# A change to a kernel

A Trainium2 kernel in Tile. Each change is traced through the code before it is run; then its result is given, and at the end why.

## The inputs

From the reference program:

~~~python
D_MODEL = 2048
BATCH = 1
SEQ = 512
DEPTH = 1
N_MIXERS = 2
GRID_W = 64
N_HEADS = 16
HEAD_DIM = D_MODEL // N_HEADS
WIN_H_MAX = 8
WIN_W = 16
CONV_WIDTH = 31
D_FF = 4 * D_MODEL
N_CONV_LAYERS = (DEPTH + N_MIXERS - 1) // N_MIXERS
N_NA_LAYERS = DEPTH // N_MIXERS
NORM_EPS = 1e-5
kernel_name = "hybrid_conformer_natten_encoder"
_drawn_inputs = setup_inputs
def setup_inputs(seed: int = 0) -> dict:
    key = jax.random.key(seed)
    ks = jax.random.split(key, 24)
    def nrm(k, shape, scale):
        return jax.random.normal(k, shape, jnp.float32) * scale
    d = D_MODEL
    return {
        "x": nrm(ks[0], (BATCH, SEQ, d), 1.0),
        "norm_mix_g": 1.0 + nrm(ks[1], (DEPTH, d), 0.02),
        "norm_ffn_g": 1.0 + nrm(ks[2], (DEPTH, d), 0.02),
        "final_norm_g": 1.0 + nrm(ks[3], (d,), 0.02),
        "conv_w_pw1": nrm(ks[4], (N_CONV_LAYERS, d, 2 * d), d ** -0.5),
        "conv_b_pw1": nrm(ks[5], (N_CONV_LAYERS, 2 * d), 0.02),
        "conv_w_dw": nrm(ks[6], (N_CONV_LAYERS, CONV_WIDTH, d), CONV_WIDTH ** -0.5),
        "conv_b_dw": nrm(ks[7], (N_CONV_LAYERS, d), 0.02),
        "conv_ln_g": 1.0 + nrm(ks[8], (N_CONV_LAYERS, d), 0.02),
        "conv_ln_b": nrm(ks[9], (N_CONV_LAYERS, d), 0.02),
        "conv_w_pw2": nrm(ks[10], (N_CONV_LAYERS, d, d), d ** -0.5),
        "conv_b_pw2": nrm(ks[11], (N_CONV_LAYERS, d), 0.02),
        "na_w_qkv": nrm(ks[12], (N_NA_LAYERS, d, 3 * d), d ** -0.5),
        "na_b_qkv": nrm(ks[13], (N_NA_LAYERS, 3 * d), 0.02),
        "na_rpb": nrm(ks[14], (N_NA_LAYERS, N_HEADS, 2 * WIN_H_MAX - 1, 2 * WIN_W - 1), 0.1),
        "na_w_o": nrm(ks[15], (N_NA_LAYERS, d, d), d ** -0.5),
        "na_b_o": nrm(ks[16], (N_NA_LAYERS, d), 0.02),
        "ffn_w_up": nrm(ks[17], (DEPTH, d, D_FF), d ** -0.5),
        "ffn_w_down": nrm(ks[18], (DEPTH, D_FF, d), D_FF ** -0.5),
    }
def setup_inputs(seed=0):
    import zlib
    import numpy as np
    out = dict(_drawn_inputs(seed))
    spreads = {}
    factors = {'norm_mix_g': 4.394,
     'norm_ffn_g': 3.32,
     'final_norm_g': 8.683,
     'conv_b_pw1': 4.394,
     'conv_ln_g': 4.199,
     'conv_ln_b': 4.88,
     'conv_b_pw2': 3.203,
     'conv_b_dw': 7.13}
    for name, (base, spread) in spreads.items():
        noise = np.random.default_rng([zlib.crc32(name.encode()), seed]).standard_normal(out[name].shape)
        drawn = base * np.exp(spread * noise) if base else spread * noise
        out[name] = __import__('jax').numpy.asarray(drawn.astype(out[name].dtype))
    for name, factor in factors.items():
        out[name] = (out[name] * factor).astype(out[name].dtype)
    return out
~~~

## The kernel

This version passes the check below.

~~~python
from contextlib import ExitStack
import concourse.bass as bass
import concourse.tile as tile
from concourse import mybir
from concourse.masks import make_identity
from concourse._compat import with_exitstack
F32 = mybir.dt.float32
F32R = mybir.dt.float32r
AF = mybir.ActivationFunctionType
ALU = mybir.AluOpType
PSUM = bass.MemoryType.PSUM
P = 128
T = 512
D = 2048
DFF = 8192
NK = D // P
CW = 31
HALF = CW // 2
UW = T + CW - 1
EPS = 1e-5
C_GMIX, C_GFFN, C_GFIN, C_BA, C_BG, C_BDW, C_LNG, C_LNB, C_BPW2 = (16 * i for i in range(9))
HT = T // 2
EDGE = HT + 16
POOL_TAPS = [5] * 14 + [10]
LAST_POOL, LAST_PE = (4, 4), (4, 14)
PE_TAPS = max(LAST_PE)
PRE = 2
PRO_PIECES = 2
SHIFT_FROM = 4
WARM = 16
FF_CHUNK = 1024
FIN_POOL = (3, 7)
@with_exitstack
def conformer_layer(ctx: ExitStack, tc: tile.TileContext, xT, vecs, wdw, w1, w2, wup, wdn, outT):
    nc = tc.nc
    const = ctx.enter_context(tc.tile_pool(name="const", bufs=1))
    acts = ctx.enter_context(tc.tile_pool(name="acts", bufs=1))
    wpool = ctx.enter_context(tc.tile_pool(name="wpool", bufs=4))
    pp = ctx.enter_context(tc.tile_pool(name="pp", bufs=4, space=PSUM))
    vec = const.tile([P, 144], F32, name="vec")
    wd = const.tile([P, NK, CW], F32, name="wd")
    ones = const.tile([P, P], F32, name="ones")
    nc.vector.memset(ones, 1.0)
    ident = const.tile([P, P], F32, name="ident")
    make_identity(nc, ident)
    tiny = const.tile([P, 1], F32, name="tiny")
    nc.scalar.activation(out=tiny, in_=ones[:, 0:1], func=AF.Sigmoid)
    nmean = const.tile([P, P], F32, name="nmean")
    nc.vector.memset(nmean, -1.0 / P)
    mhalf = const.tile([P, 4], F32, name="mhalf")
    nc.vector.memset(mhalf, -0.5)
    def col(base, k):
        return vec[:, base + k : base + k + 1]
    pieces = []
    w1v = w1.rearrange("(k p) (s c) -> p s k c", p=P, s=2)
    for j in range(NK):
        for k in range(0, NK, 4):
            pieces.append((w1v[:, :, k : k + 4, j * P : (j + 1) * P], [P, 2, 4, P]))
    n_p1 = len(pieces)
    def wide(w, r0, c0):
        pieces.append((w[r0 : r0 + 2 * P, c0 : c0 + 512].rearrange("(k p) c -> p k c", p=P), [P, 2, 512]))
    for g in range(4):
        for k in range(0, NK, 2):
            wide(w2, k * P, g * 512)
    for c in range(DFF // FF_CHUNK):
        for g in range(FF_CHUNK // 512):
            for k in range(0, NK, 2):
                wide(wup, k * P, c * FF_CHUNK + g * 512)
        for g in range(4):
            for k in range(0, FF_CHUNK // P, 2):
                wide(wdn, c * FF_CHUNK + k * P, g * 512)
    raws, prepped = {}, {}
    state = {"raw": 0, "prep": 0}
    def fetch(upto):
        while state["raw"] < min(upto, len(pieces)):
            i = state["raw"]
            src, shape = pieces[i]
            r = wpool.tile(shape, F32, tag="wr", name=f"wr{i}")
            if len(shape) == 4:
                for s in range(2):
                    nc.sync.dma_start(out=r[:, s], in_=src[:, s])
            else:
                nc.sync.dma_start(out=r, in_=src)
            raws[i] = r
            state["raw"] += 1
    def prep(upto):
        fetch(upto + 2)
        while state["prep"] < min(upto, len(pieces)):
            i = state["prep"]
            shape = pieces[i][1]
            r = raws.pop(i)
            hi = wpool.tile(shape, F32R, tag="wh", name=f"wh{i}")
            lo = wpool.tile(shape, F32R, tag="wl", name=f"wl{i}")
            eng = nc.gpsimd if PRO_PIECES <= i < n_p1 + 2 else nc.vector
            for sl in (slice(0, 1), slice(1, 2)) if i == 0 else (slice(0, 2),):
                nc.scalar.copy(out=hi[:, sl], in_=r[:, sl])
                eng.tensor_tensor(out=lo[:, sl], in0=r[:, sl], in1=hi[:, sl].bitcast(F32), op=ALU.subtract)
            prepped[i] = (hi, lo)
            state["prep"] += 1
    def mm3(out, wh, wl, xh, xl, start, stop, **kw):
        nc.tensor.matmul(out, lhsT=wh, rhs=xh, start=start, stop=False, **kw)
        nc.tensor.matmul(out, lhsT=wh, rhs=xl, start=False, stop=False, **kw)
        nc.tensor.matmul(out, lhsT=wl, rhs=xh, start=False, stop=stop, **kw)
    def bank(tag, name):
        return pp.tile([P, T], F32, tag=tag, name=name)
    def spread(r, name, pool, out=None):
        n = r.shape[1]
        dg = pool.tile([P, n, P], F32, tag=f"diag{n}", name=f"dg_{name}", bufs=1)
        nc.vector.tensor_tensor(
            out=dg,
            in0=ident[:, None, :].to_broadcast([P, n, P]),
            in1=r[:, :, None].to_broadcast([P, n, P]),
            op=ALU.mult,
        )
        if out is None:
            out = bank("x", f"sp_{name}")[:, 0 : n * P]
        nc.tensor.matmul(out, lhsT=ones, rhs=dg.rearrange("p a b -> p (a b)"), start=True, stop=True)
        return out
    def colsum(b, c0, parts, t0, n, first, last):
        for i, part in enumerate(parts):
            for t in range(n):
                nc.tensor.matmul(
                    b[:, c0 + t : c0 + t + 1],
                    lhsT=part[:, t0 + t * P : t0 + (t + 1) * P],
                    rhs=ones[:, 0:1],
                    start=first and i == 0 and t == 0,
                    stop=last and i == len(parts) - 1,
                    skip_group_check=True,
                )
    def rms_scale(parts, name, pool, t0=0, n=4):
        b = bank("x", f"cs_{name}")
        colsum(b, 0, parts, t0, n, True, True)
        ms = pool.tile([P, n], F32, tag=f"ms{n}", name=f"ms_{name}", bufs=2)
        nc.vector.tensor_scalar(out=ms, in0=b[:, 0:n], scalar1=1.0 / D, scalar2=EPS, op0=ALU.mult, op1=ALU.add)
        r = pool.tile([P, n], F32, tag=f"rr{n}", name=f"rr_{name}", bufs=2)
        nc.gpsimd.tensor_tensor(out=r, in0=ms, in1=mhalf[:, 0:n], op=ALU.pow)
        return spread(r, name, pool)
    p1 = ExitStack()
    ph1 = p1.enter_context(tc.tile_pool(name="ph1", bufs=2, reuse_waits="tile"))
    warm = bank("x", "warm")
    for _ in range(WARM):
        nc.tensor.matmul(warm[:, 0:P], lhsT=ones, rhs=ones, start=True, stop=True)
    xg = [ph1.tile([P, 4, T], F32, tag=f"v{g}", name=f"x{g}", bufs=1) for g in range(4)]
    def load_x(k, n):
        nc.sync.dma_start(
            out=xg[k // 4][:, k % 4 : k % 4 + n, :],
            in_=xT[k * P : (k + n) * P].rearrange("(k p) t -> p k t", p=P),
        )
    nc.scalar.dma_start(out=vec, in_=vecs)
    load_x(0, 1)
    fetch(1)
    load_x(1, 1)
    load_x(2, 2)
    load_x(4, 2)
    fetch(2)
    load_x(6, 2)
    load_x(8, 4)
    fetch(3)
    load_x(12, 4)
    fetch(4)
    nc.sync.dma_start(out=wd, in_=wdw)
    ubuf = [ph1.tile([P, UW], F32, tag=f"u{i}", name=f"u{i}", bufs=1) for i in range(3)]
    for u in ubuf:
        nc.gpsimd.memset(u[:, 0:HALF], 0.0)
        nc.gpsimd.memset(u[:, HALF + T : UW], 0.0)
    def x_of(k):
        return xg[k // 4][:, k % 4, :]
    def split_scaled(pool, tag, name, src, g):
        hi = pool.tile([P, T], F32R, tag=tag[0], name=f"{name}h", bufs=1)
        lo = pool.tile([P, T], F32R, tag=tag[1], name=f"{name}l", bufs=1)
        nc.scalar.activation(out=hi, in_=src, func=AF.Copy, scale=g)
        nc.vector.scalar_tensor_tensor(
            out=lo, in0=src, scalar=g, in1=hi.bitcast(F32), op0=ALU.mult, op1=ALU.subtract
        )
        return hi, lo
    ah, al = [None] * NK, [None] * NK
    ssp = bank("x", "ssx")
    ss = ph1.tile([P, T], F32, tag="S", name="ss", bufs=1)
    for k in range(NK):
        if k % 4 == 0:
            prep(k // 4 + 1)
        ah[k], al[k] = split_scaled(acts, (f"a{2 * k}", f"a{2 * k + 1}"), f"hx{k}", x_of(k), col(C_GMIX, k))
    for k in range(NK):
        sq = ph1.tile([P, T], F32, tag="sq", name=f"sqx{k}")
        if k % 2:
            nc.gpsimd.tensor_mul(out=sq, in0=x_of(k), in1=x_of(k))
        else:
            nc.scalar.activation(out=sq, in_=x_of(k), func=AF.Square)
        if k == 0:
            nc.vector.tensor_copy(out=ssp, in_=sq)
        else:
            nc.vector.tensor_add(out=ss if k == NK - 1 else ssp, in0=sq, in1=ssp)
    def pw1(j, t0=0, n=T, more=False):
        pa, pg = bank("mm", f"pa{j}_{t0}")[:, 0:n], bank("mm", f"pg{j}_{t0}")[:, 0:n]
        for k in range(0, NK, 4):
            i = 4 * j + k // 4
            prep(min(i + 4, n_p1))
            wh, wl = prepped[i] if more else prepped.pop(i)
            for kk in range(4):
                xh, xl = ah[k + kk][:, t0 : t0 + n], al[k + kk][:, t0 : t0 + n]
                for s, b in ((0, pa), (1, pg)):
                    mm3(b, wh[:, s, kk], wl[:, s, kk], xh, xl, k + kk == 0, k + kk == NK - 1)
        return pa, pg
    vg = [None] * 4
    box = {}
    def glu(j, pa, pg, t0=0):
        n = pa.shape[1]
        tg = ph1.tile([P, T], F32, tag="tg", name=f"tg{j}_{t0}", bufs=1)[:, 0:n]
        if j < PRE:
            nc.vector.tensor_mul(out=tg, in0=pg, in1=box["rmix"])
            pg = tg
        nc.scalar.activation(out=tg, in_=pg, func=AF.Sigmoid, bias=col(C_BG, j))
        if j == NK - 1 and t0:
            nc.scalar.activation(out=tiny, in_=tg[:, 0:1], func=AF.Silu)
        if j < PRE:
            ta = ph1.tile([P, T], F32, tag="ta", name=f"ta{j}", bufs=1)
            nc.vector.tensor_mul(out=ta, in0=pa, in1=box["rmix"])
            pa = ta
        nc.vector.scalar_tensor_tensor(
            out=ubuf[j % 3][:, HALF + t0 : HALF + t0 + n],
            in0=pa,
            scalar=col(C_BA, j),
            in1=tg,
            op0=ALU.add,
            op1=ALU.mult,
        )
    def conv(j, npool, npe=0, t0=0, n=T):
        u = ubuf[j % 3][:, t0 : t0 + n + CW - 1]
        pc = box["nkt"][:, t0 : t0 + n] if j >= SHIFT_FROM else None
        for c in range(npool):
            pm = ph1.tile([P, T], F32, tag="pm", name=f"pm{j}_{t0}_{c}", bufs=3)[:, 0:n]
            if c == 0:
                nc.scalar.activation(
                    out=pm, in_=u[:, 0:n], func=AF.Identity, scale=wd[:, j, 0:1], bias=col(C_BDW, j)
                )
            else:
                nc.scalar.activation(out=pm, in_=u[:, c : c + n], func=AF.Copy, scale=wd[:, j, c : c + 1])
            if pc is None:
                pc = pm
            else:
                pn = ph1.tile([P, T], F32, tag="pc", name=f"pc{j}_{t0}_{c}")[:, 0:n]
                nc.gpsimd.tensor_add(out=pn, in0=pc, in1=pm)
                pc = pn
        if npe:
            acce = bank("mm", f"acce{t0}")[:, 0:n]
            for i in range(npe):
                c = CW - 1 - i
                nc.tensor.matmul(acce, lhsT=box["dgw"][:, i], rhs=u[:, c : c + n], start=i == 0, stop=i == npe - 1)
        vt = ph1.tile([P, T], F32, tag="vt", name=f"vt{j}_{t0}")[:, 0:n]
        chain = [bank("x", f"acc{j}_{t0}{i}")[:, 0:n] for i in range(2)]
        end = CW - npe
        for c in range(npool, end):
            acc = chain[(c - npool) % 2]
            if c < npool + 2:
                nc.vector.tensor_scalar_mul(out=acc, in0=u[:, c : c + n], scalar1=wd[:, j, c : c + 1])
            else:
                nc.vector.scalar_tensor_tensor(
                    out=acc if c < end - 1 else vt,
                    in0=u[:, c : c + n],
                    scalar=wd[:, j, c : c + 1],
                    in1=acc,
                    op0=ALU.mult,
                    op1=ALU.add,
                )
        nc.vector.tensor_add(out=vt, in0=vt, in1=chain[(end - npool) % 2])
        if j % 4 == 0:
            vg[j // 4] = ph1.tile([P, 4, T], F32, tag=f"v{j // 4}", name=f"v{j // 4}", bufs=1)
        v = vg[j // 4][:, j % 4, t0 : t0 + n]
        if j == NK - 1:
            if npe:
                nc.vector.tensor_add(out=vt, in0=vt, in1=acce)
            nc.vector.tensor_add(out=v, in0=vt, in1=pc)
        else:
            nc.gpsimd.tensor_add(out=v, in0=vt, in1=pc)
    def shift():
        kb = bank("x", "kb")
        nc.tensor.matmul(kb, lhsT=nmean, rhs=vg[0][:, 0, :], start=True, stop=True)
        box["nkt"] = ph1.tile([P, T], F32, name="nkt", bufs=1)
        nc.scalar.copy(out=box["nkt"], in_=kb)
    def sums(j):
        v = vg[j // 4][:, j % 4, :]
        if j < SHIFT_FROM:
            nc.gpsimd.tensor_add(out=v, in0=v, in1=box["nkt"])
        sq = ph1.tile([P, T], F32, tag="sq", name=f"sq{j}")
        nc.scalar.activation(out=sq, in_=v, func=AF.Square)
        if j == 0:
            box["S"] = ph1.tile([P, T], F32, tag="S", name="S", bufs=1)
            box["Q"] = ph1.tile([P, T], F32, tag="Q", name="Q", bufs=1)
            nc.gpsimd.tensor_copy(out=box["S"], in_=v)
            nc.gpsimd.tensor_copy(out=box["Q"], in_=sq)
        else:
            nc.gpsimd.tensor_add(out=box["S"], in0=box["S"], in1=v)
            nc.gpsimd.tensor_add(out=box["Q"], in0=box["Q"], in1=sq)
    for j in range(NK - 1):
        banks = pw1(j)
        if j == 0:
            rbank = rms_scale([ss], "mix", ph1)
            box["rmix"] = ph1.tile([P, T], F32, name="rmix", bufs=1)
            nc.scalar.copy(out=box["rmix"], in_=rbank)
        if j == PRE - 1:
            for k in range(NK):
                t = ph1.tile([P, T], F32, tag="pm", name=f"xn{k}", bufs=3)
                nc.vector.tensor_mul(out=t, in0=x_of(k), in1=rbank)
                ah[k], al[k] = split_scaled(acts, (f"a{2 * k}", f"a{2 * k + 1}"), f"hn{k}", t, col(C_GMIX, k))
        glu(j, *banks)
        if j == 3:
            shift()
            for i in range(2):
                sums(i)
        if j >= 1:
            conv(j - 1, POOL_TAPS[j - 1])
            if j >= 3:
                sums(j - 1)
        if j == NK - 3:
            box["dgw"] = ph1.tile([P, PE_TAPS, P], F32, name="dgw", bufs=1)
            for i in range(PE_TAPS):
                c = CW - 1 - i
                nc.scalar.activation(out=box["dgw"][:, i], in_=ident, func=AF.Copy, scale=wd[:, NK - 1, c : c + 1])
    last = NK - 1
    halves = (0, HT)
    banks_a = pw1(last, 0, EDGE, more=True)
    conv(last - 1, POOL_TAPS[last - 1])
    sums(last - 1)
    banks_b = pw1(last, HT, HT)
    glu(last, *banks_a)
    conv(last, LAST_POOL[0], LAST_PE[0], 0, HT)
    glu(last, *(b[:, EDGE - HT : HT] for b in banks_b), EDGE)
    S, Q = box["S"], box["Q"]
    def ln_stats(h):
        t0 = halves[h]
        vlast = vg[last // 4][:, last % 4, :]
        sq = ph1.tile([P, T], F32, tag="sq", name=f"sql{h}")
        nc.scalar.activation(out=sq[:, t0 : t0 + HT], in_=vlast[:, t0 : t0 + HT], func=AF.Square)
        cb = bank("x", f"lnsum{h}")
        colsum(cb, 0, [S], t0, 2, True, False)
        colsum(cb, 2, [Q], t0, 2, False, False)
        colsum(cb, 0, [vlast], t0, 2, False, True)
        colsum(cb, 2, [sq], t0, 2, False, True)
        nmu = ph1.tile([P, 2], F32, name=f"nmu{h}", bufs=1)
        nc.vector.tensor_scalar_mul(out=nmu, in0=cb[:, 0:2], scalar1=-1.0 / D)
        m2 = ph1.tile([P, 2], F32, name=f"m2{h}", bufs=1)
        nc.vector.tensor_mul(out=m2, in0=nmu, in1=nmu)
        var = ph1.tile([P, 2], F32, name=f"var{h}", bufs=1)
        nc.vector.scalar_tensor_tensor(
            out=var, in0=cb[:, 2:4], scalar=1.0 / D, in1=m2, op0=ALU.mult, op1=ALU.subtract
        )
        nc.vector.tensor_scalar(out=var, in0=var, scalar1=0.0, scalar2=EPS, op0=ALU.max, op1=ALU.add)
        lnr = ph1.tile([P, 2], F32, name=f"lnr{h}", bufs=1)
        nc.gpsimd.tensor_tensor(out=lnr, in0=var, in1=mhalf[:, 0:2], op=ALU.pow)
        sb = bank("x", f"lnsp{h}")
        spread(nmu, f"mu{h}", ph1, sb[:, 0:HT])
        nc.scalar.copy(out=mus[:, t0 : t0 + HT], in_=sb[:, 0:HT])
        spread(lnr, f"lnr{h}", ph1, sb[:, HT:T])
        return sb[:, HT:T]
    sh, sl = [None] * NK, [None] * NK
    mus = ph1.tile([P, T], F32, tag="rmix2", name="mus", bufs=1)
    def ln(k, h, on_vector):
        tok = slice(halves[h], halves[h] + HT)
        v = vg[k // 4][:, k % 4, tok]
        t = ph1.tile([P, T], F32, tag="pc", name=f"lt{k}_{h}")[:, 0:HT]
        (nc.vector if on_vector else nc.gpsimd).tensor_add(out=t, in0=v, in1=mus[:, tok])
        t2 = ph1.tile([P, T], F32, tag="vt", name=f"lu{k}_{h}")[:, 0:HT]
        nc.vector.tensor_mul(out=t2, in0=t, in1=rstd[h])
        s = ph1.tile([P, T], F32, tag="pm", name=f"ls{k}_{h}", bufs=3)[:, 0:HT]
        nc.scalar.activation(out=s, in_=t2, func=AF.Silu, scale=col(C_LNG, k), bias=col(C_LNB, k))
        if h == 0:
            sh[k] = acts.tile([P, T], F32R, tag=f"a{2 * k}", name=f"sh{k}")
            sl[k] = acts.tile([P, T], F32R, tag=f"a{2 * k + 1}", name=f"sl{k}")
        nc.scalar.copy(out=sh[k][:, tok], in_=s)
        nc.vector.tensor_sub(out=sl[k][:, tok], in0=s, in1=sh[k][:, tok].bitcast(F32))
    rstd = [ln_stats(0)]
    conv(last, LAST_POOL[1], LAST_PE[1], HT, HT)
    prep(n_p1 + 4)
    for k in range(3):
        ln(k, 0, k < 2)
    rstd.append(ln_stats(1))
    for k in range(3, 8):
        ln(k, 0, False)
    for k in range(8):
        ln(k, 1, k < 2)
    for k in range(8, NK):
        for h in range(2):
            ln(k, h, False)
    p1.close()
    ph2 = ctx.enter_context(tc.tile_pool(name="ph2", bufs=2, reuse_waits="tile"))
    ng = {"n": 0}
    pi = {"i": n_p1}
    def group(nk, rows_hi, rows_lo, midway=None, split=0):
        tag = "mm" if ng["n"] % 2 == 0 else "x"
        n = ng["n"]
        ng["n"] += 1
        banks = [bank(tag, f"g{n}_{m}") for m in range(4)]
        i0 = pi["i"]
        pi["i"] += nk // 2
        spans = [(h * HT, HT, p) for h in range(2) for p in range(split)]
        spans += [(0, T, p) for p in range(split, nk // 2)]
        for t0, w, p in spans:
            prep(i0 + p + 3)
            if midway is not None and p == nk // 4:
                midway()
            wh, wl = prepped[i0 + p]
            tok = slice(t0, t0 + w)
            order = [(kk, m) for kk in range(2) for m in range(4)]
            if w < T:
                order = [(kk, m) for m in range(4) for kk in range(2)]
            for kk, m in order:
                k = 2 * p + kk
                c = slice(m * P, (m + 1) * P)
                mm3(
                    banks[m][:, tok],
                    wh[:, kk, c],
                    wl[:, kk, c],
                    rows_hi[k][:, tok],
                    rows_lo[k][:, tok],
                    k == 0 and t0 == 0,
                    k == nk - 1,
                    skip_group_check=split > 0,
                )
        return banks
    hT = [ph2.tile([P, 4, T], F32, tag=f"h{g}", name=f"h{g}", bufs=1) for g in range(4)]
    for g in range(4):
        nc.sync.dma_start(out=hT[g], in_=xT[g * 4 * P : (g + 1) * 4 * P].rearrange("(k p) t -> p k t", p=P))
    gh, gl = [], []
    Q2 = ph2.tile([P, T], F32, tag="Q2", name="Q2", bufs=1)
    for g in range(4):
        banks = group(NK, sh, sl, split=4 if g == 0 else 0)
        for m in range(4):
            k = 4 * g + m
            h = hT[g][:, m, :]
            nc.vector.scalar_tensor_tensor(
                out=h, in0=banks[m], scalar=col(C_BPW2, k), in1=h, op0=ALU.add, op1=ALU.add
            )
            if g < 3:
                hi, lo = split_scaled(ph2, (f"b{2 * k}", f"b{2 * k + 1}"), f"g{k}", h, col(C_GFFN, k))
            else:
                hi, lo = split_scaled(acts, (f"a{16 + 2 * m}", f"a{17 + 2 * m}"), f"g{k}", h, col(C_GFFN, k))
            gh.append(hi)
            gl.append(lo)
            sq = ph2.tile([P, T], F32, tag="sq", name=f"sqh{k}")
            nc.scalar.activation(out=sq, in_=h, func=AF.Square)
            if k == 0:
                nc.gpsimd.tensor_copy(out=Q2, in_=sq)
            else:
                nc.gpsimd.tensor_add(out=Q2, in0=Q2, in1=sq)
    r2 = const.tile([P, T], F32, name="r2")
    def ffn_scale():
        nc.scalar.copy(out=r2, in_=rms_scale([Q2], "ffn", ph2))
    n_chunks = DFF // FF_CHUNK
    kc = FF_CHUNK // P
    Q3 = ph2.tile([P, T], F32, tag="Q2", name="Q3", bufs=1)
    for c in range(n_chunks):
        zh, zl = [], []
        for g in range(kc // 4):
            banks = group(NK, gh, gl, ffn_scale if c == 0 and g == 0 else None)
            for m in range(4):
                k = 4 * g + m
                t = acts.tile([P, T], F32, tag=f"a{24 + k % 3}", name=f"zt{c}_{k}")
                nc.vector.scalar_tensor_tensor(
                    out=t, in0=banks[m], scalar=0.0, in1=r2, op0=ALU.max, op1=ALU.mult
                )
                z = acts.tile([P, T], F32, tag=f"a{27 + k % 3}", name=f"z{c}_{k}")
                nc.scalar.activation(out=z, in_=t, func=AF.Square)
                hi = acts.tile([P, T], F32R, tag=f"a{2 * k}", name=f"zh{c}_{k}")
                lo = acts.tile([P, T], F32R, tag=f"a{2 * k + 1}", name=f"zl{c}_{k}")
                nc.scalar.copy(out=hi, in_=z)
                nc.vector.tensor_sub(out=lo, in0=z, in1=hi.bitcast(F32))
                zh.append(hi)
                zl.append(lo)
        for g in range(4):
            end = c == n_chunks - 1
            tail = end and g == 3
            banks = group(kc, zh, zl, split=kc // 2 if tail else 0)
            for t0, w in ((0, HT), (HT, HT)) if tail else ((0, T),):
                tok = slice(t0, t0 + w)
                parts = [Q3]
                for m in range(4):
                    k = 4 * g + m
                    h = hT[g][:, m, tok]
                    nc.vector.tensor_add(out=h, in0=h, in1=banks[m][:, tok])
                    if end:
                        sq = ph2.tile([P, T], F32, tag=f"b{k}", name=f"sqo{k}_{t0}", bufs=1)
                        nc.scalar.activation(out=sq[:, tok], in_=h, func=AF.Square)
                        nc.scalar.activation(out=h, in_=h, func=AF.Copy, scale=col(C_GFIN, k))
                        if t0:
                            parts.append(sq)
                        elif k == 0:
                            nc.vector.tensor_copy(out=Q3[:, tok], in_=sq[:, tok])
                        else:
                            nc.vector.tensor_add(out=Q3[:, tok], in0=Q3[:, tok], in1=sq[:, tok])
                if not tail:
                    continue
                rf = rms_scale(parts, f"fin{t0}", ph2, t0, 2)
                rfs = ph2.tile([P, T], F32, tag="sq", name=f"rfs{t0}")[:, 0:HT]
                nc.scalar.copy(out=rfs, in_=rf)
                for gg in range(4):
                    for k2 in range(0, 4, 2):
                        h2 = hT[gg][:, k2 : k2 + 2, tok]
                        if 2 * gg + k2 // 2 in FIN_POOL:
                            nc.gpsimd.tensor_mul(out=h2, in0=h2, in1=rfs[:, None, :].to_broadcast([P, 2, HT]))
                        else:
                            nc.vector.tensor_mul(out=h2, in0=h2, in1=rf[:, None, :].to_broadcast([P, 2, HT]))
                    nc.sync.dma_start(
                        out=outT[4 * gg * P : 4 * (gg + 1) * P, tok].rearrange("(k p) t -> p k t", p=P),
                        in_=hT[gg][:, :, tok],
                    )
def kernel(**inputs):
    import numpy as np
    import concourse.bacc as bacc
    from concourse.bass_utils import run_bass_kernel_spmd
    a = {k: np.asarray(v) for k, v in inputs.items()}
    def cols(v):
        return v.reshape(-1, P).T
    arrays = {
        "xT": np.ascontiguousarray(a["x"][0].T),
        "vecs": np.ascontiguousarray(
            np.concatenate(
                [
                    cols(a["norm_mix_g"][0]),
                    cols(a["norm_ffn_g"][0]),
                    cols(a["final_norm_g"]),
                    cols(a["conv_b_pw1"][0]),
                    cols(a["conv_b_dw"][0]),
                    cols(a["conv_ln_g"][0]),
                    cols(a["conv_ln_b"][0]),
                    cols(a["conv_b_pw2"][0]),
                ],
                axis=1,
            )
        ),
        "wdw": np.ascontiguousarray(a["conv_w_dw"][0].reshape(CW, NK, P).transpose(2, 1, 0)),
        "w1": np.ascontiguousarray(a["conv_w_pw1"][0]),
        "w2": np.ascontiguousarray(a["conv_w_pw2"][0]),
        "wup": np.ascontiguousarray(a["ffn_w_up"][0]),
        "wdn": np.ascontiguousarray(a["ffn_w_down"][0]),
    }
    nc = bacc.Bacc("TRN2", target_bir_lowering=False, num_devices=1)
    args = [
        nc.dram_tensor(n, v.shape, mybir.dt.from_np(v.dtype), kind="ExternalInput").ap() for n, v in arrays.items()
    ]
    out = nc.dram_tensor("outT", (D, T), F32, kind="ExternalOutput").ap()
    with tile.TileContext(nc, schedule_with_timeline_sim=True) as tc:
        conformer_layer(tc, *args, out)
    r = run_bass_kernel_spmd(nc, [arrays], core_ids=[0])
    return np.ascontiguousarray(r.results[0]["outT"].T)[None]
~~~

## The check

Each version is built for the chip and then run in the instruction-level simulator with its race detector on. The run must end, and the outputs must be finite and agree with the reference within bounds. A version can fail by a data race, a semaphore race, a deadlock, NaN or inf, wrong values, a read of memory that it has not written, or a refusal by the build. The simulator fills memory that was never written with NaN and refuses most reads of bytes that still belong to an earlier tile. Tile gives a tile its slot at its first write; tiles of one tag take their slots in the order in which the code first writes them, while other ready work may be reordered; a deadlock over slots is found when the kernel is built.

## Change 1, to the kernel above

~~~diff
--- before.py
+++ after.py
@@ -25,9 +25,14 @@
 LAST_POOL, LAST_PE = (4, 4), (4, 14)
 PE_TAPS = max(LAST_PE)
 PRE = 2
-PRO_PIECES = 2
+SQ_ENG = "APAAAPAAAPAAAPAA"
+PRO_PIECES = 4
 SHIFT_FROM = 4
-WARM = 16
+WARM = 12
+X_AT = (1, 3, 6)
+PE_AT = (4, 9, 11)
+LN_FIRST = 3
+LN_AT = ((0, 2), (0, 3), (HT, 0))
 FF_CHUNK = 1024
 FIN_POOL = (3, 7)
 @with_exitstack
@@ -36,7 +41,8 @@
     const = ctx.enter_context(tc.tile_pool(name="const", bufs=1))
     acts = ctx.enter_context(tc.tile_pool(name="acts", bufs=1))
     wpool = ctx.enter_context(tc.tile_pool(name="wpool", bufs=4))
-    pp = ctx.enter_context(tc.tile_pool(name="pp", bufs=4, space=PSUM))
+    pp = ctx.enter_context(tc.tile_pool(name="pp", bufs=1, space=PSUM))
+    ctx.enter_context(tc.manual_schedule(engines={mybir.EngineType.PE}))
     vec = const.tile([P, 144], F32, name="vec")
     wd = const.tile([P, NK, CW], F32, name="wd")
     ones = const.tile([P, P], F32, name="ones")
@@ -101,9 +107,10 @@
         nc.tensor.matmul(out, lhsT=wh, rhs=xh, start=start, stop=False, **kw)
         nc.tensor.matmul(out, lhsT=wh, rhs=xl, start=False, stop=False, **kw)
         nc.tensor.matmul(out, lhsT=wl, rhs=xh, start=False, stop=stop, **kw)
+    banks_of = {"mm": 4, "x": 3, "y": 1}
     def bank(tag, name):
-        return pp.tile([P, T], F32, tag=tag, name=name)
-    def spread(r, name, pool, out=None):
+        return pp.tile([P, T], F32, tag=tag, name=name, bufs=banks_of[tag])
+    def spread(r, name, pool, out=None, tag="x"):
         n = r.shape[1]
         dg = pool.tile([P, n, P], F32, tag=f"diag{n}", name=f"dg_{name}", bufs=1)
         nc.vector.tensor_tensor(
@@ -113,7 +120,7 @@
             op=ALU.mult,
         )
         if out is None:
-            out = bank("x", f"sp_{name}")[:, 0 : n * P]
+            out = bank(tag, f"sp_{name}")[:, 0 : n * P]
         nc.tensor.matmul(out, lhsT=ones, rhs=dg.rearrange("p a b -> p (a b)"), start=True, stop=True)
         return out
     def colsum(b, c0, parts, t0, n, first, last):
@@ -127,17 +134,17 @@
                     stop=last and i == len(parts) - 1,
                     skip_group_check=True,
                 )
-    def rms_scale(parts, name, pool, t0=0, n=4):
-        b = bank("x", f"cs_{name}")
+    def rms_sum(parts, name, pool, t0=0, n=4, tag="x"):
+        b = bank(tag, f"cs_{name}")
         colsum(b, 0, parts, t0, n, True, True)
         ms = pool.tile([P, n], F32, tag=f"ms{n}", name=f"ms_{name}", bufs=2)
         nc.vector.tensor_scalar(out=ms, in0=b[:, 0:n], scalar1=1.0 / D, scalar2=EPS, op0=ALU.mult, op1=ALU.add)
         r = pool.tile([P, n], F32, tag=f"rr{n}", name=f"rr_{name}", bufs=2)
         nc.gpsimd.tensor_tensor(out=r, in0=ms, in1=mhalf[:, 0:n], op=ALU.pow)
-        return spread(r, name, pool)
+        return r
     p1 = ExitStack()
     ph1 = p1.enter_context(tc.tile_pool(name="ph1", bufs=2, reuse_waits="tile"))
-    warm = bank("x", "warm")
+    warm = bank("y", "warm")
     for _ in range(WARM):
         nc.tensor.matmul(warm[:, 0:P], lhsT=ones, rhs=ones, start=True, stop=True)
     xg = [ph1.tile([P, 4, T], F32, tag=f"v{g}", name=f"x{g}", bufs=1) for g in range(4)]
@@ -180,23 +187,25 @@
         if k % 4 == 0:
             prep(k // 4 + 1)
         ah[k], al[k] = split_scaled(acts, (f"a{2 * k}", f"a{2 * k + 1}"), f"hx{k}", x_of(k), col(C_GMIX, k))
-    for k in range(NK):
-        sq = ph1.tile([P, T], F32, tag="sq", name=f"sqx{k}")
-        if k % 2:
-            nc.gpsimd.tensor_mul(out=sq, in0=x_of(k), in1=x_of(k))
+        sq = ph1.tile([P, T], F32, tag=("sq", "vt", "pc")[k % 3], name=f"sqx{k}")
+        eng = SQ_ENG[k]
+        if eng == "A":
+            nc.scalar.activation(out=sq, in_=x_of(k), func=AF.Square)
         else:
-            nc.scalar.activation(out=sq, in_=x_of(k), func=AF.Square)
+            (nc.gpsimd if eng == "P" else nc.vector).tensor_mul(out=sq, in0=x_of(k), in1=x_of(k))
         if k == 0:
             nc.vector.tensor_copy(out=ssp, in_=sq)
         else:
             nc.vector.tensor_add(out=ss if k == NK - 1 else ssp, in0=sq, in1=ssp)
-    def pw1(j, t0=0, n=T, more=False):
+    def pw1(j, t0=0, n=T, more=False, hooks=None):
         pa, pg = bank("mm", f"pa{j}_{t0}")[:, 0:n], bank("mm", f"pg{j}_{t0}")[:, 0:n]
         for k in range(0, NK, 4):
             i = 4 * j + k // 4
             prep(min(i + 4, n_p1))
             wh, wl = prepped[i] if more else prepped.pop(i)
             for kk in range(4):
+                if hooks and k + kk in hooks:
+                    hooks[k + kk]()
                 xh, xl = ah[k + kk][:, t0 : t0 + n], al[k + kk][:, t0 : t0 + n]
                 for s, b in ((0, pa), (1, pg)):
                     mm3(b, wh[:, s, kk], wl[:, s, kk], xh, xl, k + kk == 0, k + kk == NK - 1)
@@ -224,9 +233,9 @@
             op0=ALU.add,
             op1=ALU.mult,
         )
-    def conv(j, npool, npe=0, t0=0, n=T):
+    def conv(j, npool, t0=0, n=T, acce=None, npe=0):
         u = ubuf[j % 3][:, t0 : t0 + n + CW - 1]
-        pc = box["nkt"][:, t0 : t0 + n] if j >= SHIFT_FROM else None
+        pc = None
         for c in range(npool):
             pm = ph1.tile([P, T], F32, tag="pm", name=f"pm{j}_{t0}_{c}", bufs=3)[:, 0:n]
             if c == 0:
@@ -241,46 +250,58 @@
                 pn = ph1.tile([P, T], F32, tag="pc", name=f"pc{j}_{t0}_{c}")[:, 0:n]
                 nc.gpsimd.tensor_add(out=pn, in0=pc, in1=pm)
                 pc = pn
-        if npe:
-            acce = bank("mm", f"acce{t0}")[:, 0:n]
-            for i in range(npe):
-                c = CW - 1 - i
-                nc.tensor.matmul(acce, lhsT=box["dgw"][:, i], rhs=u[:, c : c + n], start=i == 0, stop=i == npe - 1)
         vt = ph1.tile([P, T], F32, tag="vt", name=f"vt{j}_{t0}")[:, 0:n]
-        chain = [bank("x", f"acc{j}_{t0}{i}")[:, 0:n] for i in range(2)]
+        if n < T:
+            b = bank("x", f"acc{j}_{t0}")
+            chain = [b[:, 0:n], b[:, n : 2 * n]]
+        else:
+            chain = [bank("x", f"acc{j}_{i}") for i in range(2)]
         end = CW - npe
         for c in range(npool, end):
             acc = chain[(c - npool) % 2]
-            if c < npool + 2:
+            src = acc
+            if c == npool and j >= SHIFT_FROM:
+                src = box["kb"][:, t0 : t0 + n]
+            elif c < npool + 2:
                 nc.vector.tensor_scalar_mul(out=acc, in0=u[:, c : c + n], scalar1=wd[:, j, c : c + 1])
-            else:
-                nc.vector.scalar_tensor_tensor(
-                    out=acc if c < end - 1 else vt,
-                    in0=u[:, c : c + n],
-                    scalar=wd[:, j, c : c + 1],
-                    in1=acc,
-                    op0=ALU.mult,
-                    op1=ALU.add,
-                )
+                continue
+            nc.vector.scalar_tensor_tensor(
+                out=acc if c < end - 1 else vt,
+                in0=u[:, c : c + n],
+                scalar=wd[:, j, c : c + 1],
+                in1=src,
+                op0=ALU.mult,
+                op1=ALU.add,
+            )
         nc.vector.tensor_add(out=vt, in0=vt, in1=chain[(end - npool) % 2])
         if j % 4 == 0:
             vg[j // 4] = ph1.tile([P, 4, T], F32, tag=f"v{j // 4}", name=f"v{j // 4}", bufs=1)
         v = vg[j // 4][:, j % 4, t0 : t0 + n]
         if j == NK - 1:
             if npe:
-                nc.vector.tensor_add(out=vt, in0=vt, in1=acce)
+                nc.vector.tensor_add(out=vt, in0=vt, in1=acce[:, t0 : t0 + n])
             nc.vector.tensor_add(out=v, in0=vt, in1=pc)
         else:
             nc.gpsimd.tensor_add(out=v, in0=vt, in1=pc)
+    def conv_pe(acce, t0, n, i0, i1, npe):
+        u = ubuf[(NK - 1) % 3]
+        for i in range(i0, i1):
+            c = CW - 1 - i
+            nc.tensor.matmul(
+                acce[:, t0 : t0 + n],
+                lhsT=box["dgw"][:, i],
+                rhs=u[:, t0 + c : t0 + c + n],
+                start=i == 0,
+                stop=i == npe - 1,
+                skip_group_check=True,
+            )
     def shift():
-        kb = bank("x", "kb")
-        nc.tensor.matmul(kb, lhsT=nmean, rhs=vg[0][:, 0, :], start=True, stop=True)
-        box["nkt"] = ph1.tile([P, T], F32, name="nkt", bufs=1)
-        nc.scalar.copy(out=box["nkt"], in_=kb)
+        box["kb"] = bank("y", "kb")
+        nc.tensor.matmul(box["kb"], lhsT=nmean, rhs=vg[0][:, 0, :], start=True, stop=True)
     def sums(j):
         v = vg[j // 4][:, j % 4, :]
         if j < SHIFT_FROM:
-            nc.gpsimd.tensor_add(out=v, in0=v, in1=box["nkt"])
+            nc.vector.tensor_add(out=v, in0=v, in1=box["kb"])
         sq = ph1.tile([P, T], F32, tag="sq", name=f"sq{j}")
         nc.scalar.activation(out=sq, in_=v, func=AF.Square)
         if j == 0:
@@ -291,17 +312,26 @@
         else:
             nc.gpsimd.tensor_add(out=box["S"], in0=box["S"], in1=v)
             nc.gpsimd.tensor_add(out=box["Q"], in0=box["Q"], in1=sq)
+    def x_sum():
+        with tc.high_priority():
+            box["rr"] = rms_sum([ss], "mix", ph1)
+    def x_scale():
+        with tc.high_priority():
+            box["rbank"] = spread(box["rr"], "mix", ph1)
+            box["rmix"] = ph1.tile([P, T], F32, name="rmix", bufs=1)
+            nc.scalar.copy(out=box["rmix"], in_=box["rbank"])
     for j in range(NK - 1):
-        banks = pw1(j)
-        if j == 0:
-            rbank = rms_scale([ss], "mix", ph1)
-            box["rmix"] = ph1.tile([P, T], F32, name="rmix", bufs=1)
-            nc.scalar.copy(out=box["rmix"], in_=rbank)
+        banks = pw1(j, hooks={X_AT[1]: x_sum, X_AT[2]: x_scale} if j == X_AT[0] else None)
+        if j < PRE - 1:
+            held = banks
+            continue
         if j == PRE - 1:
             for k in range(NK):
                 t = ph1.tile([P, T], F32, tag="pm", name=f"xn{k}", bufs=3)
-                nc.vector.tensor_mul(out=t, in0=x_of(k), in1=rbank)
+                nc.vector.tensor_mul(out=t, in0=x_of(k), in1=box["rbank"])
                 ah[k], al[k] = split_scaled(acts, (f"a{2 * k}", f"a{2 * k + 1}"), f"hn{k}", t, col(C_GMIX, k))
+            if PRE == 2:
+                glu(0, *held)
         glu(j, *banks)
         if j == 3:
             shift()
@@ -322,45 +352,48 @@
     conv(last - 1, POOL_TAPS[last - 1])
     sums(last - 1)
     banks_b = pw1(last, HT, HT)
+    S, Q = box["S"], box["Q"]
+    acce = bank("x", "acce")
     glu(last, *banks_a)
-    conv(last, LAST_POOL[0], LAST_PE[0], 0, HT)
+    conv(last, LAST_POOL[0], 0, HT, acce, LAST_PE[0])
+    conv_pe(acce, 0, HT, 0, LAST_PE[0], LAST_PE[0])
     glu(last, *(b[:, EDGE - HT : HT] for b in banks_b), EDGE)
-    S, Q = box["S"], box["Q"]
+    def ln_sums(h):
+        colsum(cols, 4 * h, [S], halves[h], 2, h == 0, False)
+        colsum(cols, 4 * h + 2, [Q], halves[h], 2, False, False)
     def ln_stats(h):
         t0 = halves[h]
         vlast = vg[last // 4][:, last % 4, :]
         sq = ph1.tile([P, T], F32, tag="sq", name=f"sql{h}")
         nc.scalar.activation(out=sq[:, t0 : t0 + HT], in_=vlast[:, t0 : t0 + HT], func=AF.Square)
-        cb = bank("x", f"lnsum{h}")
-        colsum(cb, 0, [S], t0, 2, True, False)
-        colsum(cb, 2, [Q], t0, 2, False, False)
-        colsum(cb, 0, [vlast], t0, 2, False, True)
-        colsum(cb, 2, [sq], t0, 2, False, True)
+        colsum(cols, 4 * h, [vlast], t0, 2, False, True)
+        colsum(cols, 4 * h + 2, [sq], t0, 2, False, True)
+        c = cols[:, 4 * h : 4 * h + 4]
+        m2 = ph1.tile([P, 2], F32, name=f"m2{h}", bufs=1)
         nmu = ph1.tile([P, 2], F32, name=f"nmu{h}", bufs=1)
-        nc.vector.tensor_scalar_mul(out=nmu, in0=cb[:, 0:2], scalar1=-1.0 / D)
-        m2 = ph1.tile([P, 2], F32, name=f"m2{h}", bufs=1)
+        nc.vector.tensor_scalar_mul(out=nmu, in0=c[:, 0:2], scalar1=-1.0 / D)
         nc.vector.tensor_mul(out=m2, in0=nmu, in1=nmu)
         var = ph1.tile([P, 2], F32, name=f"var{h}", bufs=1)
         nc.vector.scalar_tensor_tensor(
-            out=var, in0=cb[:, 2:4], scalar=1.0 / D, in1=m2, op0=ALU.mult, op1=ALU.subtract
+            out=var, in0=c[:, 2:4], scalar=1.0 / D, in1=m2, op0=ALU.mult, op1=ALU.subtract
         )
         nc.vector.tensor_scalar(out=var, in0=var, scalar1=0.0, scalar2=EPS, op0=ALU.max, op1=ALU.add)
         lnr = ph1.tile([P, 2], F32, name=f"lnr{h}", bufs=1)
         nc.gpsimd.tensor_tensor(out=lnr, in0=var, in1=mhalf[:, 0:2], op=ALU.pow)
-        sb = bank("x", f"lnsp{h}")
-        spread(nmu, f"mu{h}", ph1, sb[:, 0:HT])
-        nc.scalar.copy(out=mus[:, t0 : t0 + HT], in_=sb[:, 0:HT])
-        spread(lnr, f"lnr{h}", ph1, sb[:, HT:T])
-        return sb[:, HT:T]
+        return nmu, lnr
+    def ln_mean(h, nmu):
+        b = rstd[:, HT:T] if h == 0 else cols[:, HT:T]
+        spread(nmu, f"mu{h}", ph1, b)
+        nc.scalar.copy(out=mus[:, halves[h] : halves[h] + HT], in_=b)
     sh, sl = [None] * NK, [None] * NK
-    mus = ph1.tile([P, T], F32, tag="rmix2", name="mus", bufs=1)
+    mus = ph1.tile([P, T], F32, name="mus", bufs=1)
     def ln(k, h, on_vector):
         tok = slice(halves[h], halves[h] + HT)
         v = vg[k // 4][:, k % 4, tok]
         t = ph1.tile([P, T], F32, tag="pc", name=f"lt{k}_{h}")[:, 0:HT]
         (nc.vector if on_vector else nc.gpsimd).tensor_add(out=t, in0=v, in1=mus[:, tok])
         t2 = ph1.tile([P, T], F32, tag="vt", name=f"lu{k}_{h}")[:, 0:HT]
-        nc.vector.tensor_mul(out=t2, in0=t, in1=rstd[h])
+        nc.vector.tensor_mul(out=t2, in0=t, in1=rstd[:, tok])
         s = ph1.tile([P, T], F32, tag="pm", name=f"ls{k}_{h}", bufs=3)[:, 0:HT]
         nc.scalar.activation(out=s, in_=t2, func=AF.Silu, scale=col(C_LNG, k), bias=col(C_LNB, k))
         if h == 0:
@@ -368,36 +401,53 @@
             sl[k] = acts.tile([P, T], F32R, tag=f"a{2 * k + 1}", name=f"sl{k}")
         nc.scalar.copy(out=sh[k][:, tok], in_=s)
         nc.vector.tensor_sub(out=sl[k][:, tok], in0=s, in1=sh[k][:, tok].bitcast(F32))
-    rstd = [ln_stats(0)]
-    conv(last, LAST_POOL[1], LAST_PE[1], HT, HT)
+    npe = LAST_PE[1]
+    conv(last, LAST_POOL[1], HT, HT, acce, npe)
+    rstd = bank("x", "rstd")
+    cols = bank("y", "cols")
+    conv_pe(acce, HT, HT, 0, PE_AT[0], npe)
+    ln_sums(0)
+    ln_sums(1)
+    conv_pe(acce, HT, HT, PE_AT[0], PE_AT[1], npe)
+    with tc.high_priority():
+        nmu, lnr = ln_stats(0)
+    conv_pe(acce, HT, HT, PE_AT[1], PE_AT[2], npe)
+    with tc.high_priority():
+        ln_mean(0, nmu)
+    conv_pe(acce, HT, HT, PE_AT[2], npe, npe)
+    with tc.high_priority():
+        spread(lnr, "lnr0", ph1, rstd[:, 0:HT])
+        for k in range(LN_FIRST):
+            ln(k, 0, k < 2)
     prep(n_p1 + 4)
-    for k in range(3):
-        ln(k, 0, k < 2)
-    rstd.append(ln_stats(1))
-    for k in range(3, 8):
+    for k in range(LN_FIRST, 8):
         ln(k, 0, False)
-    for k in range(8):
-        ln(k, 1, k < 2)
-    for k in range(8, NK):
-        for h in range(2):
-            ln(k, h, False)
-    p1.close()
-    ph2 = ctx.enter_context(tc.tile_pool(name="ph2", bufs=2, reuse_waits="tile"))
+    def second_sums():
+        box["b"] = ln_stats(1)
+    def second_mean():
+        ln_mean(1, box["b"][0])
+    def second_scale():
+        spread(box["b"][1], "lnr1", ph1, rstd[:, HT:T])
+        for k in range(8):
+            ln(k, 1, k < 2)
+        for k in range(8, NK):
+            for h in range(2):
+                ln(k, h, False)
+        p1.close()
     ng = {"n": 0}
     pi = {"i": n_p1}
-    def group(nk, rows_hi, rows_lo, midway=None, split=0):
-        tag = "mm" if ng["n"] % 2 == 0 else "x"
+    def group(nk, rows_hi, rows_lo, hooks=None, split=0):
         n = ng["n"]
         ng["n"] += 1
-        banks = [bank(tag, f"g{n}_{m}") for m in range(4)]
+        banks = box["banks"] = [bank("mm" if n % 2 == 0 else "xxxy"[m], f"g{n}_{m}") for m in range(4)]
         i0 = pi["i"]
         pi["i"] += nk // 2
         spans = [(h * HT, HT, p) for h in range(2) for p in range(split)]
         spans += [(0, T, p) for p in range(split, nk // 2)]
         for t0, w, p in spans:
             prep(i0 + p + 3)
-            if midway is not None and p == nk // 4:
-                midway()
+            if hooks and (t0, p) in hooks:
+                hooks[t0, p]()
             wh, wl = prepped[i0 + p]
             tok = slice(t0, t0 + w)
             order = [(kk, m) for kk in range(2) for m in range(4)]
@@ -417,13 +467,21 @@
                     skip_group_check=split > 0,
                 )
         return banks
-    hT = [ph2.tile([P, 4, T], F32, tag=f"h{g}", name=f"h{g}", bufs=1) for g in range(4)]
+    hT = []
+    gh, gl = [], []
+    Q2 = None
     for g in range(4):
-        nc.sync.dma_start(out=hT[g], in_=xT[g * 4 * P : (g + 1) * 4 * P].rearrange("(k p) t -> p k t", p=P))
-    gh, gl = [], []
-    Q2 = ph2.tile([P, T], F32, tag="Q2", name="Q2", bufs=1)
-    for g in range(4):
-        banks = group(NK, sh, sl, split=4 if g == 0 else 0)
+        hooks = {}
+        if g == 0:
+            hooks = {LN_AT[0]: second_sums, LN_AT[1]: second_mean, LN_AT[2]: second_scale}
+        banks = group(NK, sh, sl, hooks, split=4 if g == 0 else 0)
+        if g == 0:
+            ph2 = ctx.enter_context(tc.tile_pool(name="ph2", bufs=2, reuse_waits="tile"))
+            for i in range(4):
+                t = ph2.tile([P, 4, T], F32, tag=f"h{i}", name=f"h{i}", bufs=1)
+                nc.sync.dma_start(out=t, in_=xT[i * 4 * P : (i + 1) * 4 * P].rearrange("(k p) t -> p k t", p=P))
+                hT.append(t)
+            Q2 = ph2.tile([P, T], F32, tag="Q2", name="Q2", bufs=1)
         for m in range(4):
             k = 4 * g + m
             h = hT[g][:, m, :]
@@ -443,15 +501,18 @@
             else:
                 nc.gpsimd.tensor_add(out=Q2, in0=Q2, in1=sq)
     r2 = const.tile([P, T], F32, name="r2")
+    def ffn_sum():
+        box["rr"] = rms_sum([Q2], "ffn", ph2)
     def ffn_scale():
-        nc.scalar.copy(out=r2, in_=rms_scale([Q2], "ffn", ph2))
+        nc.scalar.copy(out=r2, in_=spread(box["rr"], "ffn", ph2))
+    ffn_hooks = {(0, 3): ffn_sum, (0, 5): ffn_scale}
     n_chunks = DFF // FF_CHUNK
     kc = FF_CHUNK // P
     Q3 = ph2.tile([P, T], F32, tag="Q2", name="Q3", bufs=1)
     for c in range(n_chunks):
         zh, zl = [], []
         for g in range(kc // 4):
-            banks = group(NK, gh, gl, ffn_scale if c == 0 and g == 0 else None)
+            banks = group(NK, gh, gl, ffn_hooks if c == 0 and g == 0 else None)
             for m in range(4):
                 k = 4 * g + m
                 t = acts.tile([P, T], F32, tag=f"a{24 + k % 3}", name=f"zt{c}_{k}")
@@ -468,41 +529,59 @@
                 zl.append(lo)
         for g in range(4):
             end = c == n_chunks - 1
-            tail = end and g == 3
-            banks = group(kc, zh, zl, split=kc // 2 if tail else 0)
-            for t0, w in ((0, HT), (HT, HT)) if tail else ((0, T),):
-                tok = slice(t0, t0 + w)
-                parts = [Q3]
-                for m in range(4):
-                    k = 4 * g + m
-                    h = hT[g][:, m, tok]
-                    nc.vector.tensor_add(out=h, in0=h, in1=banks[m][:, tok])
-                    if end:
-                        sq = ph2.tile([P, T], F32, tag=f"b{k}", name=f"sqo{k}_{t0}", bufs=1)
-                        nc.scalar.activation(out=sq[:, tok], in_=h, func=AF.Square)
-                        nc.scalar.activation(out=h, in_=h, func=AF.Copy, scale=col(C_GFIN, k))
-                        if t0:
-                            parts.append(sq)
-                        elif k == 0:
-                            nc.vector.tensor_copy(out=Q3[:, tok], in_=sq[:, tok])
-                        else:
-                            nc.vector.tensor_add(out=Q3[:, tok], in0=Q3[:, tok], in1=sq[:, tok])
-                if not tail:
-                    continue
-                rf = rms_scale(parts, f"fin{t0}", ph2, t0, 2)
-                rfs = ph2.tile([P, T], F32, tag="sq", name=f"rfs{t0}")[:, 0:HT]
-                nc.scalar.copy(out=rfs, in_=rf)
-                for gg in range(4):
-                    for k2 in range(0, 4, 2):
-                        h2 = hT[gg][:, k2 : k2 + 2, tok]
-                        if 2 * gg + k2 // 2 in FIN_POOL:
-                            nc.gpsimd.tensor_mul(out=h2, in0=h2, in1=rfs[:, None, :].to_broadcast([P, 2, HT]))
-                        else:
-                            nc.vector.tensor_mul(out=h2, in0=h2, in1=rf[:, None, :].to_broadcast([P, 2, HT]))
-                    nc.sync.dma_start(
-                        out=outT[4 * gg * P : 4 * (gg + 1) * P, tok].rearrange("(k p) t -> p k t", p=P),
-                        in_=hT[gg][:, :, tok],
-                    )
+            if end and g == 3:
+                break
+            banks = group(kc, zh, zl)
+            for m in range(4):
+                k = 4 * g + m
+                h = hT[g][:, m, :]
+                nc.vector.tensor_add(out=h, in0=h, in1=banks[m])
+                if end:
+                    sq = ph2.tile([P, T], F32, tag=f"b{k}", name=f"sqo{k}", bufs=1)
+                    nc.scalar.activation(out=sq, in_=h, func=AF.Square)
+                    nc.scalar.activation(out=h, in_=h, func=AF.Copy, scale=col(C_GFIN, k))
+                    if k == 0:
+                        nc.vector.tensor_copy(out=Q3, in_=sq)
+                    else:
+                        nc.vector.tensor_add(out=Q3, in0=Q3, in1=sq)
+    sqs = [ph2.tile([P, T], F32, tag=f"b{12 + m}", name=f"sqo{12 + m}", bufs=1) for m in range(4)]
+    def finish(t0):
+        tok = slice(t0, t0 + HT)
+        for m in range(4):
+            h = hT[3][:, m, tok]
+            nc.vector.tensor_add(out=h, in0=h, in1=box["banks"][m][:, tok])
+            nc.scalar.activation(out=sqs[m][:, tok], in_=h, func=AF.Square)
+            nc.scalar.activation(out=h, in_=h, func=AF.Copy, scale=col(C_GFIN, 12 + m))
+            if t0 == 0:
+                nc.vector.tensor_add(out=Q3[:, tok], in0=Q3[:, tok], in1=sqs[m][:, tok])
+    def fin_sum(t0=0):
+        box["rr"] = rms_sum([Q3] if t0 == 0 else [Q3] + sqs, f"fin{t0}", ph2, t0, 2, "mm")
+    def fin_scale(t0=0):
+        tok = slice(t0, t0 + HT)
+        rf = spread(box["rr"], f"fin{t0}", ph2, tag="mm")
+        rfs = ph2.tile([P, T], F32, tag="sq", name=f"rfs{t0}")[:, 0:HT]
+        nc.scalar.copy(out=rfs, in_=rf)
+        for gg in range(4):
+            for k2 in range(0, 4, 2):
+                h2 = hT[gg][:, k2 : k2 + 2, tok]
+                if 2 * gg + k2 // 2 in FIN_POOL:
+                    nc.gpsimd.tensor_mul(out=h2, in0=h2, in1=rfs[:, None, :].to_broadcast([P, 2, HT]))
+                else:
+                    nc.vector.tensor_mul(out=h2, in0=h2, in1=rf[:, None, :].to_broadcast([P, 2, HT]))
+            nc.sync.dma_start(
+                out=outT[4 * gg * P : 4 * (gg + 1) * P, tok].rearrange("(k p) t -> p k t", p=P),
+                in_=hT[gg][:, :, tok],
+            )
+    group(
+        kc,
+        zh,
+        zl,
+        {(HT, 0): lambda: finish(0), (HT, 2): fin_sum, (HT, 3): fin_scale},
+        split=kc // 2,
+    )
+    finish(HT)
+    fin_sum(HT)
+    fin_scale(HT)
 def kernel(**inputs):
     import numpy as np
     import concourse.bacc as bacc
~~~

### Trace

1. The hunks in order.
   - Constants: `SQ_ENG`, `PRO_PIECES = 4`, `WARM = 12`, and hook positions.
   - Pools: `pp` goes to `bufs=1` with `banks_of = {"mm": 4, "x": 3, "y": 1}`, and PE gets a manual schedule.
   - `spread` takes a tag, and `rms_scale` becomes `rms_sum`. `warm` moves to tag y.
   - Input squares use tags sq, vt and pc, on engines chosen by `SQ_ENG`.
   - `pw1` gets hooks. `conv` starts a chain from `box["kb"]`, puts half-width chains in one bank, and takes `acce` as an argument.
   - `conv_pe` is new. `shift` keeps kb in PSUM and `sums` adds it on Vector.
   - `x_sum`/`x_scale` are hooked into `pw1(1)`, and glu(0) is delayed.
   - LayerNorm statistics use `cols` (y) and `rstd` (x).
   - `group` gets hooks, `ph2` opens after group 0, the FFN scale is split in two, and the tail is rewritten as `finish`, `fin_sum` and `fin_scale`.

2. PSUM space. 4 + 3 + 1 = 8 tiles of [128, 512] F32, 2048 bytes each, one bank each. The Trainium skill's PSUM page gives 8 banks of 2 KiB, so the pool fits exactly.

3. Prologue. `sq` tags rotate: k=0 sq, k=1 vt, k=2 pc, k=15 sq. All are [P, T], matching later tiles of those tags. `SQ_ENG` has 16 letters, A or P. GpSimd reads and writes SBUF only there; the adds into `ssp` are on Vector, with one PSUM input. k=15 writes `ss`, which `x_sum` reads later.

4. Do the held banks of j=0 starve tag mm? pa0 and pg0 stay live, and pa1 and pg1 take the other two slots. `glu(0, *held)` stands before pw1(2), so pa2 waits only on Vector and Scalar work that needs pw1(1) and `rmix`. x_sum sits at k=3 and x_scale at k=6 of pw1(1), both before any `hn` split. `rr` depends on `ss`, not on a later matmul. No cycle.

5. Tag x early: ssp, cs_mix, sp_mix, then acc0_0 and acc0_1. When conv(0) starts, ssp and cs_mix have been read out, so two slots are free while rbank may still be live.

6. kb. `shift` at j=3 writes tag y from vg[0][:,0,:], after conv(0) wrote it and before `sums(0)` alters it. For j=0..3 `sums` adds kb on Vector; GpSimd could not read PSUM. For j>=4, trip c=npool gives acc = u*w + kb, c=npool+1 gives a plain product, and the rest use `src = acc`. Each instruction has at most one PSUM input. For j=4, npool=5: c=5 and 6 start the chains, c=30 writes `vt` from chain[1], and the final add takes chain[(31-5)%2] = chain[0]. All taps are counted once, and `pc = None` no longer adds the shift a second time.

7. Last channel block, first half. The old `conv` issued the PE taps into `acce` before the Vector code that adds them. That block is removed. The new order is:
   `conv(last, LAST_POOL[0], 0, HT, acce, LAST_PE[0])`
   `conv_pe(acce, 0, HT, 0, LAST_PE[0], LAST_PE[0])`
   Who writes acce[:, 0:256] before its read? `acce = bank("x", "acce")` only names the tile. Within conv, j=15 and npe=4 reach `nc.vector.tensor_add(out=vt, in0=vt, in1=acce[:, t0 : t0 + n])`. No instruction before it in the code touches `acce`. The four matmuls, c=30..27, are issued by the following call.

8. Could the scheduler move the matmuls ahead? Dependencies are taken from the order in which the code issues accesses. The read comes first, so the matmul is a write after a read and must follow the add; no read-after-write edge exists. The manual PE schedule fixes PE order and provides no Vector wait on a later matmul. A slot is given at the first write, so at this read the tile has no slot at all, and no written bytes of its own. Nothing in the printed lines closes this.

9. Second half repeats it: `conv(last, LAST_POOL[1], HT, HT, acce, npe)` reads acce[:, 256:512], and only afterwards do `conv_pe(acce, HT, HT, 0, PE_AT[0], npe)` and its continuations write columns 256..511. Half 0's matmuls covered only 0..255. The 14 taps would thus be missing from `v` as well.

10. Sum of half-width chains: `b[:, 0:n]` and `b[:, n:2n]` share a bank, but Vector alone accesses both. This one is harmless.

11. `cols` and `rstd`. cols takes y after kb, whose last reader is conv(last, HT). The first colsum has start=True at column 0; h=1 columns 4..7 find clear bits and overwrite, then accumulate. ln_mean(0) starts in rstd[:, HT:T]; later starts clear bits and leave data alone, and no open group is broken there. ln_mean(1) writes cols[:, HT:T] after the columns 4..7 matmuls closed. Correct as ordered.

12. Group hooks. second_sums at (0,2), second_mean at (0,3), second_scale at (256,0): each stands before the second-half matmuls that read sh[:, 256:]. k=8..15 are written there, before p=4. `p1.close()` runs inside group 0, and `ph2` opens after it. Weight pieces held for both halves block i0+4 until (256,0), but slot-blocked work need not hold back ready activations.

13. Tail. Groups number 4 + 8*6 = 52, so the last is n=51, on xxxy, while fin_sum and fin_scale use mm. `box["banks"]` is set before any hook, and finish(0) at (256,0) follows all four first-half pieces. This resolves cleanly.

14. Weighing. The fault is the read of `acce` before any write in program order, first in half 0 and again in half 1. It is certain on every schedule, since the only ordering edge runs the wrong way. It may surface as a refused read of an unallocated or unwritten tile, or as NaN from fresh bytes; the read of unwritten memory comes first. The forecast is a failure by such a read.

Verdict before the run: it reads memory that it has not written, or goes out of bounds (chance of passing: 4 in 100).

### Result

The version read memory that it had not written, or went out of bounds.

~~~text
RuntimeError: Attempt to read data for psum tensor acce_3355 (id: 70) accessed memory that's potentially conflicting with
  - acc14_1_3229 (line 112, id: 67)
~~~

## Trying a fix

Step 7 found this fault: `conv(last, ...)` reads columns 0 to 255 of `acce`, the message's `acce_3355` (id 70), before `conv_pe` writes them. The still unwritten tile therefore meets `acc14_1_3229` (id 67), a chain bank of `conv(14)`. Step 9's second half needs the same cure.

~~~diff
--- before.py
+++ after.py
@@ -234,5 +234,5 @@
             op1=ALU.mult,
         )
-    def conv(j, npool, t0=0, n=T, acce=None, npe=0):
+    def conv(j, npool, t0=0, n=T, npe=0):
         u = ubuf[j % 3][:, t0 : t0 + n + CW - 1]
         pc = None
@@ -277,11 +277,12 @@
         if j % 4 == 0:
             vg[j // 4] = ph1.tile([P, 4, T], F32, tag=f"v{j // 4}", name=f"v{j // 4}", bufs=1)
+        if j == NK - 1:
+            return vt, pc
         v = vg[j // 4][:, j % 4, t0 : t0 + n]
-        if j == NK - 1:
-            if npe:
-                nc.vector.tensor_add(out=vt, in0=vt, in1=acce[:, t0 : t0 + n])
-            nc.vector.tensor_add(out=v, in0=vt, in1=pc)
-        else:
-            nc.gpsimd.tensor_add(out=v, in0=vt, in1=pc)
+        nc.gpsimd.tensor_add(out=v, in0=vt, in1=pc)
+    def conv_end(acce, t0, n, vt, pc):
+        v = vg[(NK - 1) // 4][:, (NK - 1) % 4, t0 : t0 + n]
+        nc.vector.tensor_add(out=vt, in0=vt, in1=acce[:, t0 : t0 + n])
+        nc.vector.tensor_add(out=v, in0=vt, in1=pc)
     def conv_pe(acce, t0, n, i0, i1, npe):
         u = ubuf[(NK - 1) % 3]
@@ -356,6 +357,7 @@
     acce = bank("x", "acce")
     glu(last, *banks_a)
-    conv(last, LAST_POOL[0], 0, HT, acce, LAST_PE[0])
+    part = conv(last, LAST_POOL[0], 0, HT, LAST_PE[0])
     conv_pe(acce, 0, HT, 0, LAST_PE[0], LAST_PE[0])
+    conv_end(acce, 0, HT, *part)
     glu(last, *(b[:, EDGE - HT : HT] for b in banks_b), EDGE)
     def ln_sums(h):
@@ -403,5 +405,5 @@
         nc.vector.tensor_sub(out=sl[k][:, tok], in0=s, in1=sh[k][:, tok].bitcast(F32))
     npe = LAST_PE[1]
-    conv(last, LAST_POOL[1], HT, HT, acce, npe)
+    part = conv(last, LAST_POOL[1], HT, HT, npe)
     rstd = bank("x", "rstd")
     cols = bank("y", "cols")
@@ -416,4 +418,5 @@
         ln_mean(0, nmu)
     conv_pe(acce, HT, HT, PE_AT[2], npe, npe)
+    conv_end(acce, HT, HT, *part)
     with tc.high_priority():
         spread(lnr, "lnr0", ph1, rstd[:, 0:HT])
~~~

Each half now reads `acce` only after its 4 or 14 matmuls, and both results reach `vlast` before their sums. `kb` is still read before `cols` takes tag y. The held `vt` and `pc` are merged before `ln` asks for those two-slot tags, and tag x needs three banks at most. What remains is a fault in the untested hooks, pool change or tail that the first one hid. Chance of passing: 85 in 100.

The patched version passed the check.

The pass confirms the order matmuls, then add, in both halves; the patched version was not run on a chip. The patch cures the fault. `conv_end` keeps the two adds in the order that they had in `conv`; the first needs `acce`, so `vt` and `pc` of the second half stay held until the 14 matmuls are done. No run tested the second half's edit alone. No further place shows the same slip.

## Why change 1 failed

Tile orders accesses by code order, so a matmul issued after the add becomes a write after a read, and nothing makes Vector wait for it. The rule comes from the code and the stated check. The passing kernel had the same add, but `conv` itself issued the tap matmuls into `acce` above it.

On a chip the add would take leftover PSUM contents in place of taps 27 to 30, and of 14 taps in the second half, so values would be wrong (not run). The Trainium skill's PSUM page says that nothing resets PSUM data within a process, so a kernel starts with whatever the previous kernel on that core left.

The trace in hindsight. The forecast of the trace was right. Steps 7, 8 and 9 decided it and hold: who writes `acce` before the add, why the scheduler cannot mend the order, and that the second half repeats it. Recounted: taps 30 to 27 for 4 matmuls, 52 groups with the last numbered 51, 16 letters in `SQ_ENG`, and chain[0] as the final add for j=4. Step 14 allowed a refused read or NaN; the refused read came. The bank and slot counts of steps 4 and 12 are supported by the pass of the patched version, which keeps those lines.

To carry over. When a helper that both wrote and read a tile is split into several calls, check at each call site that the writes which a read needs still come before it in code order, since Tile orders accesses by that order and gives the tile its slot only at its first write.
